# A change to a kernel

A Trainium2 kernel in Tile. Each change is traced through the code before it is run; then its result is given, and at the end why.

## The inputs

From the reference program:

~~~python
D_MODEL = 1024
BATCH = 1
SEQ = 256
DEPTH = 2
CTX_LEN = 256
GRID_W = 64
EPS = 1e-6
N_BRANCH = 4
BRANCH_W = 512
Q_BLOCK = 128
ROPE_BASE = 10000.0
MLA_HEADS = 8
MLA_NOPE = 64
MLA_ROPE = 32
MLA_V = 64
MLA_Q_RANK = 256
MLA_KV_RANK = 128
NA_HEADS = 8
NA_HEAD_DIM = 64
NA_WIN_R = 8
NA_WIN_C = 16
HY_WIDTH = 512
HY_ORDER = 2
HY_SHORT = 3
HY_EMB = 33
HY_FFN = 64
HY_TARGET = 1e-2
HY_FAST_DECAY_PCT = 0.3
HY_SLOW_DECAY_PCT = 1.5
GLA_HEADS = 4
GLA_DK = 64
GLA_DV = 128
GLA_GATE_RANK = 16
GLA_TAU = 16.0
GLA_CHUNK = 64
IN_TOTAL = (MLA_Q_RANK + MLA_KV_RANK + MLA_ROPE + MLA_HEADS * MLA_V
            + 4 * NA_HEADS * NA_HEAD_DIM + (HY_ORDER + 2) * HY_WIDTH
            + 2 * GLA_HEADS * GLA_DK + 2 * GLA_HEADS * GLA_DV + 2 * GLA_GATE_RANK
            + N_BRANCH * D_MODEL)
Z_NAMES = ('mla_z', 'na_z', 'hy_z', 'gla_z')
kernel_name = 'hybrid_parallel_mla_na_hyena_gla'
~~~

The reference program's inputs, by name, type and shape:

~~~text
x: float32 [1, 256, 1024]
c: float32 [1, 1024]
ctx: float32 [1, 256, 1024]
c_ctx: float32 [1024]
ada_w: float32 [2, 1024, 3072]
ada_b: float32 [2, 3072]
pre_g: float32 [2, 1024]
post_g: float32 [2, 1024]
w_in: float32 [2, 1024, 10688]
mla_q_norm: float32 [2, 256]
mla_w_uq: float32 [2, 256, 768]
mla_kv_norm: float32 [2, 128]
mla_w_ukv: float32 [2, 128, 1024]
na_rpb: float32 [2, 8, 15, 31]
hy_conv_w: float32 [2, 3, 1536]
hy_conv_b: float32 [2, 1536]
hy_pe_w1: float32 [2, 33, 64]
hy_pe_b1: float32 [2, 64]
hy_pe_freq: float32 [2, 2, 64]
hy_pe_w2: float32 [2, 64, 64]
hy_pe_b2: float32 [2, 64]
hy_pe_w3: float32 [2, 64, 2048]
hy_skip: float32 [2, 2, 512]
gla_wg2: float32 [2, 2, 16, 256]
gla_bg: float32 [2, 2, 256]
gla_norm: float32 [2, 128]
w_branch: float32 [2, 4, 512, 1024]
w_out: float32 [2, 1024, 1024]
~~~

## The kernel

This version passes the check below. Parts that the changes do not touch are left out, as marked.

~~~python
import math
from contextlib import ExitStack
import numpy as np
import concourse.bass as bass
import concourse.tile as tile
from concourse import mybir
F32 = mybir.dt.float32
F32R = mybir.dt.float32r
U8 = mybir.dt.uint8
AF = mybir.ActivationFunctionType
ALU = mybir.AluOpType
AX = mybir.AxisListType
P = 128
D = 1024
KT = D // P
SEQ = 256
CTX = 256
NTOK = CTX + SEQ
DEPTH = 2
GRID_W = 64
EPS = 1e-6
CHUNK = 64
# ... lines 23 to 36 left out
    for name, at in (
        [(z, _start(z)) for z in Z_NAMES]
        + [(f"na_{c}", _start("na_qkv") + 512 * i) for i, c in enumerate("qkv")]
        + [(f"hy_{c}", _start("hy_proj") + 512 * i) for i, c in enumerate(("x1", "x2", "u"))]
        + [("gla_qk", _start("gla_qk")), ("gla_v", _start("gla_v"))]
        + [(f"merge{i}", _start("merge") + 512 * i) for i in range(8)]
# ... lines 43 to 47 left out
for _n, _c in CHUNKS.items():
    CH_OFF[_n] = _o
    _o += D * len(_c)
W_TOTAL = _o
BY_CHANNEL = Z_NAMES + ("na_q", "na_k", "hy_x1", "hy_x2", "hy_u", "gla_qk")
# ... lines 53 to 59 stand in the diff
def _constants():
    f32 = np.float32
    out = {}
    out["ident"] = np.eye(P, dtype=f32)
    k = np.arange(128)[None, :] + 0.5
    j = np.arange(128)[:, None]
# ... lines 66 to 77 left out
    win = np.exp(-t_norm[:, None] * deltas[None, :]).astype(f32)
# ... lines 79 to 85 left out
    sign = np.repeat(np.array([-1.0, 1.0, -1.0, 1.0]), 8)
    sin = np.concatenate([np.zeros((CTX, 32)), np.sin(a4) * sign]).astype(f32)
    krt = np.stack([cos, sin])
    out["kr_tab"] = np.ascontiguousarray(krt[:, CTX:].reshape(2, 2, P, 32).transpose(2, 1, 0, 3))
    sc = 96.0 ** -0.5
    ev = np.concatenate([np.ones((64, NTOK)), cos.T, sin.T]) * sc
# ... lines 92 to 100 stand in the diff
    return out
def _pieces(w, k, n):
    b, rows, cols = w.shape
    return w.reshape(b, rows // (k * P), k, P, cols // n, n).transpose(0, 4, 1, 3, 2, 5).reshape(b, -1)
def _layout(x, c, ctx, c_ctx, ada_w, ada_b, pre_g, post_g, w_in, mla_q_norm, mla_w_uq, mla_kv_norm, mla_w_ukv, na_rpb,
            hy_conv_w, hy_conv_b, hy_pe_w1, hy_pe_b1, hy_pe_freq, hy_pe_w2, hy_pe_b2, hy_pe_w3, hy_skip, gla_wg2, gla_bg,
            gla_norm, w_branch, w_out):
    L = DEPTH
    f32 = np.float32
# ... lines 110 to 117 stand in the diff
        wi.append(_pieces(w_in[:, :, cols], *((KT, P) if name in BY_CHANNEL else (4, len(cols) // 2))))
    d["w_in"] = np.concatenate(wi, axis=1)
    d["w_branch"] = _pieces(w_branch.reshape(L * 4, 512, D), 4, 256).reshape(L, 4, 4, -1)
    d["w_out"] = _pieces(w_out, 4, 256).reshape(L, 8, -1)
    par = np.zeros((L, P, NPAR), f32)
    def put(name, a):
# ... lines 124 to 129 stand in the diff
    put("conv_b", hy_conv_b.reshape(L, 12, P).transpose(0, 2, 1))
    put("bg", gla_bg.reshape(L, 4, P).transpose(0, 2, 1))
    put("gla_norm", gla_norm[:, :, None])
    put("b1", hy_pe_b1[:, :, None])
    put("f1", hy_pe_freq[:, 0, :, None])
    put("b2", np.concatenate([hy_pe_b2, hy_pe_b2], axis=1)[:, :, None])
# ... lines 136 to 159 left out
    for r in range(2):
        wg[:, 16 * r : 16 * r + 16, r] = gla_wg2[:, r].reshape(L, 16, 2, P)
    d["wg2"] = wg
    return {k: np.ascontiguousarray(v) for k, v in d.items()}
TWO_PI = 2.0 * math.pi
PI_C1 = 6.28125
PI_C2 = float(np.float32(TWO_PI - PI_C1))
# ... lines 167 to 173 stand in the diff
class Block:
    def __init__(self, ctx, tc, dram, out):
        self.tc, self.nc, self.d, self.out = tc, tc.nc, dram, out
        pool = lambda name, bufs, **kw: ctx.enter_context(tc.tile_pool(name=name, bufs=bufs, **kw))
        self.const = pool("const", 1)
# ... lines 179 to 196 stand in the diff
        self.ab = [self.small.tile([P, 2, 2, KT], F32, tag=f"ab{l}", name=f"ab{l}") for l in range(DEPTH)]
    def spawn(self, gen, prio):
        t = Task(gen, prio, self.clock)
        i = len(self.tasks)
        while i and self.tasks[i - 1].prio > prio:
            i -= 1
        self.tasks.insert(i, t)
        return t
    def drive(self):
        while self.tasks:
            go, soon = None, None
            for t in self.tasks:
# ... lines 209 to 212 left out
                if t.ready <= self.clock:
                    go = t
                    break
                soon = t.ready if soon is None else min(soon, t.ready)
            if go is None:
                assert soon is not None, "tasks wait for one another"
# ... lines 219 to 229 left out
    def name(self, base):
        self.n += 1
        return f"{base}_{self.n}"
    def S(self, base="s", shape=(P, 512)):
        return self.s.tile(list(shape), F32, tag="s", name=self.name(base))
    def T(self, base="t", shape=(P, 512)):
        return self.tp.tile(list(shape), F32, tag="t", name=self.name(base))
    def M(self, base):
        return self.mg.tile([P, 2, 512], F32, tag="mg", name=self.name(base))
# ... lines 239 to 243 left out
    def t(self, cols, base="tiny"):
        return self.tiny.tile([P, cols], F32, tag=f"t{cols}", name=self.name(base))
    def ps(self, pool, base, shape=(P, 512)):
        return pool.tile(list(shape), F32, tag="ps", name=self.name(base))
    def mul(self, eng, out, a, b):
        eng.tensor_tensor(out=out, in0=a, in1=b, op=ALU.mult)
    def add(self, eng, out, a, b):
        eng.tensor_tensor(out=out, in0=a, in1=b, op=ALU.add)
    def sub(self, eng, out, a, b):
        eng.tensor_tensor(out=out, in0=a, in1=b, op=ALU.subtract)
    def stt(self, out, a, s, b, op0, op1):
        self.nc.vector.scalar_tensor_tensor(out=out, in0=a, scalar=s, in1=b, op0=op0, op1=op1)
    def ts(self, out, a, s1, op0, s2=None, op1=None, eng=None):
        kw = {} if op1 is None else {"op1": op1}
        (eng or self.nc.vector).tensor_scalar(out=out, in0=a, scalar1=s1, scalar2=s2, op0=op0, **kw)
    def mm(self, out, lhsT, rhs, start=True, stop=True, skip=False, cost=None):
        self.nc.tensor.matmul(out, lhsT, rhs, start=start, stop=stop, skip_group_check=skip)
        if cost is None:
            cols = 1
            for w in rhs.shape[1:]:
                cols *= w
# ... lines 265 to 273 stand in the diff
    def rstd(self, ss, cols, scale=1.0):
        nc = self.nc
        m, r = self.t(cols, "ms"), self.t(cols, "rstd")
        nc.gpsimd.tensor_scalar(out=m, in0=ss, scalar1=scale, scalar2=EPS, op0=ALU.mult, op1=ALU.add)
        nc.gpsimd.tensor_tensor(out=r, in0=m, in1=self.mhalf[:, :cols], op=ALU.pow)
        return r
    def split(self, hi, lo, src, lo_eng=None):
        self.nc.scalar.copy(hi, src)
        self.sub(lo_eng or self.nc.vector, lo, src, hi.bitcast(F32))
    def piece(self, src, k, n, spare=False):
        nc = self.nc
        raw = self.raw.tile([P, 1024], F32, tag="raw", name=self.name("raw"))
        nc.sync.dma_start(raw[:, : k * n], src.rearrange("(p f) -> p f", p=P))
        if spare:
            parts = [[self.s.tile([P, 512], F32R, tag="s", name=self.name("w")) for _ in range(2)] for _ in range(2)]
        else:
            parts = [self.wp.tile([P, 1024], F32R, tag=tag, name=self.name(tag)) for tag in ("wh", "wl")]
            parts = [(t[:, : k * n // 2], t[:, k * n // 2 : k * n]) for t in parts]
        out = []
        for f in range(2):
            hi, lo = (p[f] for p in parts)
            sl = slice(f * k * n // 2, (f + 1) * k * n // 2)
            nc.scalar.copy(hi, raw[:, sl])
            self.sub(nc.vector, lo, raw[:, sl], hi.bitcast(F32))
            out += [[t[:, i * n : i * n + n] for t in (hi, lo)] for i in range(k // 2)]
        return out
# ... lines 300 to 302 left out
    def w_tok(self, l, name, c, n=256):
        return self.rows([self.w_in(l, name, 2 * c + i, 4, n) for i in range(2)])
    @staticmethod
    def rows(halves):
        return sum(halves, []).__getitem__
    def hT(self, s, kt, a, b):
        hi, lo = self.h[s]
        return hi[:, kt, a:b], lo[:, kt, a:b]
    def tok(self, w, lhs, nk, s, base):
        ps = self.ps(self.pmm, base, (P, 2, 256))
        for i in range(2):
            for kt in range(nk):
                self.mm3(ps[:, i, :], lhs(s, kt, i * P, i * P + P), w(kt), kt == 0, kt == nk - 1)
                if kt % 2:
                    yield 0
        return ps
    def proj_chan(self, l, name, ct, streams):
        w = self.w_in(l, name, ct, KT, P)
        ps = self.ps(self.pmm, "pc")
# ... lines 322 to 327 left out
    def setup(self):
        nc, d = self.nc, self.d
        C = self.const
        cc = C.tile([P, KT, 2], F32, tag="cc", name="cc")
        nc.scalar.dma_start(cc, d["cc"])
        self.par = []
        self.mhalf = C.tile([P, 4], F32, tag="mhalf", name="mhalf")
        nc.gpsimd.memset(self.mhalf, -0.5)
        self.ones = C.tile([P, P], F32, tag="ones", name="ones")
        nc.gpsimd.memset(self.ones, 1.0)
        self.sv = C.tile([P, KT, 32], F32, tag="sv", name="sv")
        nc.gpsimd.memset(self.sv, 0.0)
        th = C.tile([P, KT, 2], F32, tag="th", name="th")
        nc.scalar.activation(th, cc, AF.Tanh, scale=0.5)
        self.ts(th, th, 0.5, ALU.mult, 0.5, ALU.add)
        self.mul(nc.vector, self.sv[:, :, 0:2], th, cc)
# ... lines 344 to 350 stand in the diff
            p = C.tile([P, NPAR], F32, tag=f"par{l}", name=f"par{l}")
            nc.scalar.dma_start(p, d["par"][l])
            self.par.append(p)
        self.ident = C.tile([P, P], F32, tag="ident", name="ident")
        nc.scalar.dma_start(self.ident, d["ident"])
        self.dft = C.tile([P, 8, P], F32, tag="dft", name="dft")
    def setup_rest(self):
        nc, d = self.nc, self.d
        C = self.const
        self.kr_tab = C.tile([P, 2, 2, 32], F32, tag="kr_tab", name="kr_tab")
        nc.scalar.dma_start(self.kr_tab, d["kr_tab"])
        self.causal = C.tile([P, 2, P], U8, tag="causal", name="causal")
        c32 = self.T("c32", (P, 2, P))
# ... lines 364 to 427 stand in the diff
        for half in range(2):
            sl = slice(half * 512, half * 512 + 512)
            pg = self.T("pg")
            nc.gpsimd.dma_start(pg, d["post_g"][l : l + 1, sl].to_broadcast([P, 512]))
            for s in streams:
                g = self.S("gate")
# ... lines 434 to 437 left out
    def norm_in(self, l, s, xt, delay=4.0):
        nc = self.nc
        yield delay
        v = 1 - s
        ab = self.ab[l]
        xn = []
        for i in range(2):
            ss = self.t(1, "ss")
            a = [self.T("xn"), self.T("xn")]
            ss2 = self.t(2, "ss2")
            for j in range(2):
                nc.scalar.activation(a[j], xt[j][:, i, :], AF.Square, accum_out=ss2[:, j : j + 1])
            self.add(nc.vector, ss, ss2[:, 0:1], ss2[:, 1:2])
            r = self.rstd(ss, 1, 1.0 / D)
# ... lines 452 to 462 stand in the diff
                for i in range(2):
                    self.tr(ps[:, kk, i * P : i * P + P], xn[i][kt // 4][:, (kt % 4) * P : (kt % 4) * P + P])
            h32 = self.T("h32", (P, 2, 256))
            for kk in range(2):
                a, b = (ab[:, v, i, 2 * q + kk : 2 * q + kk + 1] for i in (1, 0))
                if kk:
                    nc.scalar.activation(h32[:, kk, :], ps[:, kk, :], AF.Identity, scale=a, bias=b)
                else:
                    self.ts(h32[:, kk, :], ps[:, kk, :], a, ALU.mult, b, ALU.add)
            self.split(hi[:, 2 * q : 2 * q + 2, :], lo[:, 2 * q : 2 * q + 2, :], h32, nc.vector if q % 2 else nc.gpsimd)
            self.h[s] = (hi, lo)
            self.hq[s] = q + 1
            yield 1.0
    def sin_of(self, ps, l, bn, fn):
        nc = self.nc
        arg, k, r = (t[:, 0:256] for t in (self.S("arg"), self.S("argk"), self.S("argr")))
        self.ts(arg, ps, self.pp(l, bn), ALU.add, self.pp(l, fn), ALU.mult)
        self.ts(k, arg, 1.0 / TWO_PI, ALU.mult, MAGIC, ALU.add)
        self.ts(k, k, MAGIC, ALU.subtract)
        self.stt(r, k, -PI_C1, arg, ALU.mult, ALU.add)
        self.stt(arg, k, -PI_C2, r, ALU.mult, ALU.add)
        self.stt(r, k, -PI_C3, arg, ALU.mult, ALU.add)
        self.ts(r, r, PI_MAX, ALU.min, -PI_MAX, ALU.max)
        nc.scalar.activation(arg, r, AF.Sin)
        return arg
    def filter_mlp(self, l):
        nc, d = self.nc, self.d
        pos, w = self.S("pos"), self.S("w12")
        nc.scalar.dma_start(pos[:33, 0:256], d["pos"])
        nc.scalar.dma_start(w[:33, 0:64], d["w1"][l])
        nc.scalar.dma_start(w[:64, 64:192], d["w2"][l])
        return pos, w
    def filter_in(self, l, n):
        nc, d = self.nc, self.d
        w3 = []
        for dr in range(2):
            w3.append(self.S("w3"))
            col = (n * 2 + dr) * 512
            nc.sync.dma_start(w3[dr], d["w3"][l, :, col : col + 512])
        skip = self.S("skip")
        nc.scalar.dma_start(skip, d["skip"][l, n : n + 1, :].to_broadcast([P, 512]))
        return skip, w3
    def window(self):
        win = []
        for e in range(2):
            win.append(self.S("win"))
            self.nc.sync.dma_start(win[e], self.d["window"][e])
        return win
    def filters(self, l, loaded=None):
        nc, d = self.nc, self.d
        (pos, w), win, *more = loaded or (self.filter_mlp(l), None)
        yield 4.0
        ps = self.ps(self.pa, "f1")
        self.mm(ps[:64, 0:256], w[:33, 0:64], pos[:33, 0:256])
# ... lines 517 to 519 left out
        ps = self.ps(self.pa, "f2")
        self.mm(ps[:, 0:256], w[:64, 64:192], a1[:64])
        a2 = self.sin_of(ps[:, 0:256], l, "b2", "f2")
        hl = self.small.tile([P, 256], F32R, tag="a2", name=self.name("a2"))
        nc.scalar.copy(hl, a2)
        self.sub(nc.vector, hl[64:128], a2[64:128], hl.bitcast(F32)[64:128])
        a2 = hl.rearrange("p (j e) -> p e j", e=2)
        yield 6.0
        for n in range(2):
            f, ab = {}, {}
            win = win or self.window()
            skip, w3s = more[n] if more else self.filter_in(l, n)
            parts = []
            for dr in range(2):
                w3 = w3s[dr]
                hi, lo = self.F("w3h", F32R, "gh"), self.F("w3l", F32R, "gl")
                nc.scalar.copy(hi, w3)
                nc.gpsimd.memset(lo[64:128].bitcast(F32), 0.0)
                self.sub(nc.vector, lo[:64], w3[:64], hi.bitcast(F32)[:64])
                parts.append((hi, lo))
# ... lines 540 to 582 left out
    def zgate(self, l, name, outs, merge_tiles=False):
# ... lines 584 to 603 left out
        ps = self.ps(self.pa, "sc")
# ... lines 605 to 615 left out
        pp = self.ps(self.pt, "pt", (P, 4, P))
# ... lines 617 to 624 left out
    def attention(self, outs, qk, v, bias, ys, g, ct):
        last = None
        for s in outs:
            nk = 256 if s == 0 else 512
            units, pts = [], []
            for h in range(2):
                pt = [self.T("pt", (P, 2, 256)) for _ in range(nk // 256)]
                for i in range(2):
                    yield lambda: sum(not u.done for u in self.units) < 3
                    q, k = qk(h, s * 256 + i * P, nk)
                    u = self.spawn(self.unit(q, k, nk, bias[h][:, i, :] if s == 1 and bias is not None else None,
                                             [t[:, :, i * P : i * P + P] for t in pt]), 0)
                    self.units = [w for w in self.units if not w.done] + [u]
                    units.append(u)
                    yield 0
                pts.append(pt)
            last = self.spawn(self.values(units, pts, v, ys, g, ct, s), 0)
# ... lines 642 to 649 stand in the diff
                self.mm(py[64 * h : 64 * h + 64, 0:256], v(b, ct * P + 64 * h, ct * P + 64 * h + 64), pts[h][b // 2][:, b % 2, :],
                        b == 0, b == nb - 1, cost=0.22)
        sl = slice(s * 256, s * 256 + 256)
        self.gated(ys, ct, py[:, 0:256], g()[ct][:, sl], sl)
        yield 2.5
    def gated(self, ys, ct, src, g, sl):
        nc = self.nc
# ... lines 657 to 662 stand in the diff
        xt, kr, junk = self.T("xt"), self.T("kr"), self.T("junk")
        ss = self.t(2, "lss")
        if full:
            nc.scalar.activation(junk[:, 0:256], ps[:, 0:256], AF.Square, scale=1.0 / 16, accum_out=ss[:, 0:1])
# ... lines 667 to 681 left out
        sl = slice(tt * P, tt * P + P)
# ... lines 683 to 694 left out
    def mla(self, l, outs, g, ys):
# ... lines 696 to 702 left out
        ks = [self.S("ke"), self.S("ko")]
# ... lines 704 to 707 left out
        for tt in range(4):
# ... lines 709 to 715 left out
        for ct in range(4):
# ... lines 717 to 723 left out
            qs = []
# ... lines 725 to 761 left out
    def na(self, l, outs, qs, ks, v, g, ys):
        nc, d = self.nc, self.d
        for ct in range(4):
            bias = []
            for h in range(2):
                b = self.T("nab", (P, 2, 256))
                nc.gpsimd.dma_start(b, d["na_bias"][l, 2 * ct + h])
                bias.append(b)
            yield lambda: len(ks) > ct
            yield 1.5
            yield from self.attention(outs, lambda h, t0, nk: (qs[ct][h][:, t0 : t0 + P], ks[ct][:, 0:nk]), v, bias, ys, g, ct)
        yield lambda: all(t.done for t in self.pvs)
    def short_conv(self, l, which, ps, ct, outs, keep=False):
# ... lines 775 to 784 left out
    def hyena_in(self, l, name, which, outs, o):
        nc = self.nc
        ys = []
# ... lines 788 to 813 left out
    def hyena(self, l, outs, u, x1, g2, ys):
        nc = self.nc
        for n in range(2):
# ... lines 817 to 821 left out
            for s in outs:
# ... lines 823 to 863 left out
                else:
                    sl = slice(s * 256, s * 256 + 256)
# ... lines 866 to 893 left out
    def gla(self, l, outs, qkv, g, ys):
# ... lines 895 to 924 left out
        ss = {}
        for tt in o:
# ... lines 927 to 929 left out
        for tt in o:
# ... lines 931 to 944 left out
    def gla_dir(self, p, r, outs, la, q, k, v, o):
# ... lines 946 to 975 left out
        ps = self.ps(self.pt, "ktp", (P, 4, P))
        for tt in range(4):
# ... lines 978 to 982 left out
        for par in range(2):
            for c in order[:-1]:
                if c % 2 != par:
                    continue
                rows = slice(64 * par, 64 * par + 64)
# ... lines 988 to 994 left out
        for n, c in enumerate(order[:-1]):
            src = kv[c % 2][:, (c // 2) * P : (c // 2) * P + P]
# ... lines 997 to 1008 left out
        for s in outs:
# ... lines 1010 to 1012 left out
            for i in range(2):
                tt = 2 * s + i
                for h in range(2):
                    self.mm(ps[:, i, h, :], kt_[:, tt * P : tt * P + P], qp[h][:, tt * P : tt * P + P])
            nc.vector.copy_predicated(at.rearrange("p i h t -> p (i h) t"), self.causal[:, r, :].unsqueeze(1).to_broadcast([P, 4, P]),
                                      ps.rearrange("p i h t -> p (i h) t"))
            yield 0.5
# ... lines 1020 to 1026 stand in the diff
                    self.mm(po[:, i, h, :], at[:, i, h, :], v(tt, (2 * p + h) * P, (2 * p + h) * P + P), i == 0 and h == 0, False, skip=True)
            for i in range(2):
                tt = 2 * s + i
                for cc in range(2):
                    c = 2 * tt + cc
# ... lines 1032 to 1035 left out
            for i in range(2):
                dst = o[2 * s + i][:, 2 * p * P : 2 * p * P + 2 * P]
                src = po[:, i].rearrange("p h t -> p (h t)")
# ... lines 1039 to 1043 left out
    def merge_gates(self, l, i, c, outs):
        w = self.w_tok(l, f"merge{2 * i + c // 2}", c % 2)
        gates = {}
        for s in outs:
            ps = yield from self.tok(w, self.hT, KT, s, "pj")
# ... lines 1049 to 1069 stand in the diff
        if s not in mT:
            mT[s] = (self.hp.tile([P, KT, 256], F32R, tag=f"hh{s}", name=self.name("mh")),
                     self.hp.tile([P, KT, 256], F32R, tag=f"hl{s}", name=self.name("ml")))
        hi, lo = mT[s]
        for i in range(2):
            ps = self.ps(self.pt, "mt", (P, 4, P))
            for kk in range(4):
                self.tr(ps[:, kk, :], merged[s, half][:, i, kk * P : kk * P + P])
            hv, lv = hi[:, 4 * half : 4 * half + 4, i * P : i * P + P], lo[:, 4 * half : 4 * half + 4, i * P : i * P + P]
            nc.scalar.activation(hv, ps, AF.Copy, scale=0.25)
# ... lines 1080 to 1143 stand in the diff
        if l == 0:
            self.rest = self.spawn(self.ada_rest(), 2)
        gates = yield from self.gate_list(l, 0, (0, 1), outs)
        yield lambda: mla.done
# ... lines 1148 to 1153 left out
        for c in (2, 3):
            gates = yield from self.gate_list(l, 0, (c,), outs)
            yield from self.merge_list(l, 0, (c,), gates, ys, merged, True)
        ys = self.ytiles()
        box[0], box[1] = ys
        gz["gla"] = yield from self.zgate(l, "gla_z", outs)
        gates = yield from self.gate_list(l, 3, range(4), outs)
# ... lines 1161 to 1172 left out
        gz["na"] = yield from self.zgate(l, "na_z", outs)
        gates = yield from self.gate_list(l, 2, range(4), outs)
        yield lambda: hy.done
        yield from self.merge_list(l, 2, range(4), gates, ysh, merged, False)
        vs = yield from self.tok_values(l, "na_v")
# ... lines 1178 to 1206 stand in the diff
        gates = {}
# ... lines 1208 to 1241 stand in the diff
        self.spawn(layers(), 5)
        with self.tc.manual_schedule(engines={mybir.EngineType.PE}):
            self.drive()
# ... lines 1245 to 1258 left out
~~~

## The check

Each version is built for the chip and then run in the instruction-level simulator with its race detector on. The run must end, and the outputs must be finite and agree with the reference within bounds. A version can fail by a data race, a semaphore race, a deadlock, NaN or inf, wrong values, a read of memory that it has not written, or a refusal by the build. The simulator fills memory that was never written with NaN and refuses most reads of bytes that still belong to an earlier tile. Tile gives a tile its slot at its first write; tiles of one tag take their slots in the order in which the code first writes them, while other ready work may be reordered; a deadlock over slots is found when the kernel is built.

## Change 1, to the kernel above

~~~diff
--- before.py
+++ after.py
@@ -53,7 +53,7 @@
 PAR = {}
 _o = 0
 for _n, _w in (("pre_g", 8), ("q_norm", 2), ("kv_norm", 1), ("conv_w", 36), ("conv_b", 12), ("bg", 4), ("gla_norm", 1),
-               ("b1", 1), ("f1", 1), ("b2", 1), ("f2", 1)):
+               ("b1", 1), ("f1", 1), ("b2", 1), ("f2", 1), ("ada_b", 16), ("sel", 2)):
     PAR[_n] = (_o, _w)
     _o += _w
 NPAR = _o
@@ -92,9 +92,6 @@
     od = np.concatenate([cos.T, sin.T, np.ones((64, NTOK))]) * sc
     out["q_tab"] = np.ascontiguousarray(np.stack([ev, od], axis=1)[:, :, CTX:].astype(f32))
     out["q_ctx"] = np.ascontiguousarray(np.stack([ev, od], axis=1)[:, :, 0].astype(f32))
-    m = np.ones((P, NTOK), f32)
-    m[:, ::CHUNK] = 0
-    out["scan_mask"] = m
     a, b = np.arange(P)[:, None], np.arange(P)[None, :]
     same = a // CHUNK == b // CHUNK
     out["causal"] = np.stack([same & (a <= b), same & (a >= b)], axis=1).astype(f32)
@@ -110,8 +107,8 @@
     d = {}
     d["xin"] = np.concatenate([ctx[0], x[0]], axis=0).reshape(4, P, D)
     d["cc"] = np.stack([c[0].reshape(KT, P).T, c_ctx.reshape(KT, P).T], axis=2)
-    d["ada_w"] = ada_w
-    d["ada_b"] = np.repeat(ada_b.reshape(L, 3, 4, 256), 32, axis=2)
+    d["ada_w"] = ada_w.reshape(L, 2, 4, P, 3, 4, 256).transpose(0, 4, 5, 1, 3, 2, 6)
+    d["gate_b"] = np.stack([ada_b[:, 2 * D :]] * 2, axis=1)
     d["post_g"] = post_g
     wi = []
     for name, cols in CHUNKS.items():
@@ -124,6 +121,8 @@
         o, w = PAR[name]
         par[:, : a.shape[1], o : o + w] = a
     put("pre_g", pre_g.reshape(L, KT, P).transpose(0, 2, 1))
+    put("ada_b", ada_b[:, : 2 * D].reshape(L, 16, P).transpose(0, 2, 1))
+    put("sel", np.stack([(np.arange(P) % 32 == v)[None].repeat(L, 0) for v in range(2)], axis=2))
     put("q_norm", mla_q_norm.reshape(L, 2, P).transpose(0, 2, 1))
     put("kv_norm", mla_kv_norm.reshape(L, 1, P).transpose(0, 2, 1))
     put("conv_w", hy_conv_w.reshape(L, 3 * 12, P).transpose(0, 2, 1))
@@ -167,7 +166,7 @@
 PI_C3 = float(np.float32(TWO_PI - PI_C1 - PI_C2))
 PI_MAX = 3.1415925
 MAGIC = 12582912.0
-ADA_AT, ADA_STEP = (5.5, 30.0), 1.5
+ADA_AT = (6.0, 9.0, 18.0, 21.0, 29.0, 32.0, 35.0, 38.0)
 class Task:
     def __init__(self, gen, prio, ready):
         self.gen, self.prio, self.ready, self.cond, self.done = gen, prio, ready, None, False
@@ -179,18 +178,17 @@
         self.small = pool("small", 1)
         self.hp = pool("hp", 1)
         self.mg = pool("mg", 4)
-        self.raw = pool("raw", 2)
+        self.raw = pool("raw", 3)
         self.wp = pool("wp", 4)
         self.gt = pool("gt", 8)
         self.gy = pool("gy", 4)
         self.s = pool("s", 20)
-        self.tp = pool("tp", 14)
+        self.tp = pool("tp", 15)
         self.tiny = pool("tiny", 6)
         self.dr = pool("dr", 1, space=bass.MemoryType.DRAM)
-        self.pmm = pool("pmm", 3, space=bass.MemoryType.PSUM)
-        self.pa = pool("pa", 2, space=bass.MemoryType.PSUM)
+        self.pmm = pool("pmm", 2, space=bass.MemoryType.PSUM)
+        self.pa = pool("pa", 4, space=bass.MemoryType.PSUM)
         self.pt = pool("pt", 2, space=bass.MemoryType.PSUM)
-        self.py = pool("py", 1, space=bass.MemoryType.PSUM)
         self.n = 0
         self.clock = 0.0
         self.tasks = []
@@ -265,9 +263,9 @@
             cost = cols / 2400 if rhs.dtype == F32R else 4 * max(cols, 64) / 2400
         self.clock += cost
     def mm3(self, out, l, r, start, stop):
-        self.mm(out, l[0], r[0], start=start, stop=False)
-        self.mm(out, l[0], r[1], start=False, stop=False)
-        self.mm(out, l[1], r[0], start=False, stop=stop)
+        self.mm(out, l[0], r[0], start, False, skip=True)
+        self.mm(out, l[0], r[1], False, False, skip=True)
+        self.mm(out, l[1], r[0], False, stop, skip=True)
     def tr(self, out, in_):
         self.nc.tensor.transpose(out, in_, self.ident)
         self.clock += 0.107
@@ -344,7 +342,7 @@
         self.filt = [self.dr.tile([2, 4, P, 512], F32, tag=f"filt{l}", name=f"filt{l}") for l in range(DEPTH)]
         self.gate = [self.dr.tile([2, D], F32, tag=f"gate{l}", name=f"gate{l}") for l in range(DEPTH)]
         self.xres = self.dr.tile([4, P, D], F32, tag="xres", name="xres")
-    def ident_load(self):
+    def load_first(self):
         nc, d = self.nc, self.d
         C = self.const
         for l in range(DEPTH):
@@ -364,64 +362,69 @@
         nc.scalar.dma_start(c32, d["causal"])
         nc.gpsimd.tensor_copy(self.causal, c32)
         self.scan_mask = C.tile([P, NTOK], F32, tag="scan_mask", name="scan_mask")
-        nc.scalar.dma_start(self.scan_mask, d["scan_mask"])
+        nc.gpsimd.memset(self.scan_mask, 1.0)
+        nc.gpsimd.memset(self.scan_mask[:, ::CHUNK], 0.0)
         self.q_ctx = C.tile([P, 2], F32, tag="q_ctx", name="q_ctx")
         nc.scalar.dma_start(self.q_ctx, d["q_ctx"])
     def pp(self, l, name, i=0, rows=P):
         o, _ = PAR[name]
         return self.par[l][:rows, o + i : o + i + 1]
-    def ada_load(self, l, part, kt, first):
-        src = self.d["ada_w"][l, kt * P : (kt + 1) * P, part * D : (part + 1) * D]
-        if not first or part == 0 and kt < 2:
-            r = self.raw.tile([P, D], F32, tag="raw", name=self.name("adaw"))
-            self.nc.sync.dma_start(r, src)
-            return r[:, 0:512], r[:, 512:1024]
-        r = self.wp.tile([P, D], F32, tag=("wh", "wl")[kt % 2], name=self.name("adaw"))
-        self.nc.sync.dma_start(r, src)
-        return r[:, 0:512], r[:, 512:1024]
-    def ada(self, l, part, pieces=None):
-        nc, d = self.nc, self.d
-        rows = self.small.tile([P, 256], F32, tag=f"rows{part}", name=self.name("rows"))
-        nc.gpsimd.dma_start(rows, d["ada_b"][l, part])
-        for kt in range(KT):
-            if pieces:
-                w = pieces[kt]
-                yield max(0.0, ADA_AT[part] + ADA_STEP * kt - self.clock)
-            else:
-                w = self.ada_load(l, part, kt, False)
-                yield 7.0
-            if kt == 0 or not pieces:
-                ps = self.ps(self.pmm if pieces else self.pa, "ada")
-            for j in range(4):
-                self.mm(ps[32 * j : 32 * j + 32, 0:256], self.sv[:, kt, :], w[j // 2][:, (j % 2) * 256 : (j % 2) * 256 + 256],
-                        kt == 0 or not pieces, kt == KT - 1 or not pieces, skip=True, cost=0.16)
-            if kt == KT - 1 or not pieces:
-                self.add(nc.vector, rows, rows, ps[:, 0:256])
-            if not pieces:
-                yield 5.0
+    def ada_load(self, l, part, j, half, tile):
+        self.nc.sync.dma_start(tile, self.d["ada_w"][l, part, j, half].rearrange("p k n -> p (k n)"))
+        return tile
+    def ada_raw(self):
+        return self.raw.tile([P, 1024], F32, tag="raw", name=self.name("adaw"))
+    def ada_mm(self, half, w, ps, start, stop):
+        for g in range(4):
+            self.mm(ps[32 * g : 32 * g + 32, 0:256], self.sv[:, 4 * half + g, :], w[:, g * 256 : g * 256 + 256], start, stop, skip=True, cost=0.13)
+    def ada_sum(self, l, part, j, rows):
+        nc = self.nc
+        o, _ = PAR["sel"]
+        sel = self.par[l][:, o : o + 2]
+        ps = self.ps(self.pt, "adat")
         if part == 2:
-            for v in range(2):
-                for j in range(4):
-                    nc.gpsimd.dma_start(self.gate[l][v, j * 256 : j * 256 + 256], rows[32 * j + v : 32 * j + v + 1, :])
+            self.mm(ps[0:2, 0:256], sel, rows)
+            t = self.T("gb")
+            nc.gpsimd.dma_start(t[0:2, 0:256], self.d["gate_b"][l, :, j * 256 : j * 256 + 256])
+            self.add(nc.vector, t[0:2, 256:512], ps[0:2, 0:256], t[0:2, 0:256])
+            nc.gpsimd.dma_start(self.gate[l][:, j * 256 : j * 256 + 256], t[0:2, 256:512])
             return
-        yield 1.0
-        ps = self.ps(self.pt, "adat")
         for b in range(2):
-            self.tr(ps[:, b * P : b * P + P], rows[:, b * P : b * P + P])
-        view = ps[:, 0:256].rearrange("p (b j w) -> p j b w", b=2, j=4)
-        for v in range(2):
-            dst = self.ab[l][:, v, part, :].rearrange("p (j b) -> p j b", j=4)
-            src = view[:, :, :, v]
-            if part == 0:
-                nc.vector.tensor_copy(dst, src)
-            else:
-                o, w = PAR["pre_g"]
-                pre = self.par[l][:, o : o + w].rearrange("p (j b) -> p j b", j=4)
-                self.stt(dst, src, 1.0, pre, ALU.add, ALU.mult)
-        yield 1.0
+            self.mm(ps[:, 2 * b : 2 * b + 2], rows[:, b * P : b * P + P], sel)
+        dst = self.ab[l][:, :, part, 2 * j : 2 * j + 2]
+        cols = lambda name, i: self.par[l][:, PAR[name][0] + i : PAR[name][0] + i + 2].unsqueeze(1).to_broadcast([P, 2, 2])
+        self.add(nc.vector, dst, ps[:, 0:4].rearrange("p (b v) -> p v b", b=2), cols("ada_b", 8 * part + 2 * j))
+        if part == 1:
+            self.stt(dst, dst, 1.0, cols("pre_g", 2 * j), ALU.add, ALU.mult)
+    def ada_first(self, pieces):
+        for j in range(4):
+            for part in range(2):
+                yield max(0.0, ADA_AT[2 * j + part] - self.clock)
+                ps = self.ps(self.pmm, "ada")
+                for half in range(2):
+                    self.ada_mm(half, pieces[j, part, half], ps, half == 0, half == 1)
+                rows = self.T("rows")
+                self.nc.vector.tensor_copy(rows[:, 0:256], ps[:, 0:256])
+                yield 0.8
+                self.ada_sum(0, part, j, rows[:, 0:256])
+            self.abq[0] = j + 1
     def ada_rest(self):
         for l, part in ((0, 2), (1, 0), (1, 1), (1, 2)):
-            yield from self.ada(l, part)
+            for j in range(4):
+                rows = self.small.tile([P, 256], F32, tag="rows", name=self.name("rows"))
+                for half in range(2):
+                    w = self.ada_load(l, part, j, half, self.ada_raw())
+                    yield 7.0
+                    ps = self.ps(self.pa, "ada")
+                    self.ada_mm(half, w, ps, True, True)
+                    if half:
+                        self.add(self.nc.vector, rows, rows, ps[:, 0:256])
+                    else:
+                        self.nc.vector.tensor_copy(rows, ps[:, 0:256])
+                    yield 5.0
+                self.ada_sum(l, part, j, rows)
+            if l == 1 and part == 1:
+                self.abq[1] = 4
     def gates(self, l, streams):
         nc, d = self.nc, self.d
         out = {s: [] for s in streams}
@@ -452,11 +455,13 @@
             for j in range(2):
                 self.ts(a[j], xt[j][:, i, :], r, ALU.mult)
             xn.append(a)
-        yield lambda: self.ab_done[l]
         hi = self.hp.tile([P, KT, 256], F32R, tag=f"hh{s}", name=self.name("hh"))
         lo = self.hp.tile([P, KT, 256], F32R, tag=f"hl{s}", name=self.name("hl"))
         yield 5.0
         for q in range(4):
+            if self.abq[l] <= q:
+                yield lambda: self.abq[l] > q
+                yield 0.8
             ps = self.ps(self.pt, "ht", (P, 2, 256))
             for kk in range(2):
                 kt = 2 * q + kk
@@ -642,8 +647,8 @@
             self.pvs.append(last)
         return last
     def values(self, units, pts, v, ys, g, ct, s):
-        yield lambda: all(u.done for u in units)
-        py = self.ps(self.py, "y")
+        yield lambda: all(u.done for u in units) and g()
+        py = self.ps(self.pa, "y")
         nb = 2 * len(pts[0])
         for b in range(nb):
             for h in range(2):
@@ -657,6 +662,19 @@
         y = self.T("y32")
         self.mul(nc.vector, y[:, sl], src, g)
         self.split(ys[0][ct][:, sl], ys[1][ct][:, sl], y[:, sl], nc.gpsimd)
+    def latent_in(self, l, ws, streams, outs, lats):
+        ps = {2 * s + i: self.ps(self.pa if s and len(streams) > 1 else self.pmm, "pa") for s in streams for i in range(2)}
+        for q in range(4):
+            for tt in ps:
+                yield lambda: self.hq[tt // 2] > q
+                if q == 0 and tt % 2 == 0:
+                    yield 1.5
+                for a, b in ((0, 224), (224, 448)) if tt // 2 in outs else ((256, 448),):
+                    for kt in (2 * q, 2 * q + 1):
+                        w = [t[:, a % 224 : a % 224 + b - a] for t in ws[1 - a // 224](kt)]
+                        self.mm3(ps[tt][:, a:b], self.hT(tt // 2, kt, tt % 2 * P, tt % 2 * P + P), w, kt == 0, kt == KT - 1)
+        for tt in ps:
+            lats.append(self.spawn(self.latents(l, ps[tt], tt, tt // 2 in outs), 0))
     def latents(self, l, ps, tt, full):
         nc = self.nc
         s = tt // 2
@@ -1020,7 +1038,7 @@
         yield 4.0
         for s in outs:
             at = ats[s]
-            po = self.ps(self.py, "go", (P, 2, 2, P))
+            po = self.ps(self.pa, "go", (P, 2, 2, P))
             for i in range(2):
                 tt = 2 * s + i
                 for h in range(2):
@@ -1049,21 +1067,17 @@
             gates[s] = self.G("gt", (P, 2, 256))
             self.nc.scalar.activation(gates[s], ps, AF.Tanh, scale=0.5)
         return gates
-    def merge(self, l, i, c, gates, ys, merged, first, after=None):
-        nc, d = self.nc, self.d
-        w = self.rows([self.piece(d["w_branch"][l, i, c], 4, 256)])
-        for s in gates:
-            lhs = lambda s, kt, a, b: [y[kt][:, s * 256 + a : s * 256 + b] for y in ys]
-            ps = yield from self.tok(w, lhs, 4, s, "br")
-            dst = merged[s, c // 2][:, :, (c % 2) * 256 : (c % 2) * 256 + 256]
-            g = gates[s]
-            if first:
-                self.stt(dst, g, 1.0, ps, ALU.add, ALU.mult)
-            else:
-                self.stt(g, g, 1.0, ps, ALU.add, ALU.mult)
-                self.add(nc.gpsimd if after is None else nc.vector, dst, dst, g)
-            if after:
-                after(s)
+    def branch_w(self, l, i, c):
+        return self.rows([self.piece(self.d["w_branch"][l, i, c], 4, 256)])
+    def merge_one(self, w, s, c, g, ys, merged, first, eng=None):
+        lhs = lambda s, kt, a, b: [y[kt][:, s * 256 + a : s * 256 + b] for y in ys]
+        ps = yield from self.tok(w, lhs, 4, s, "br")
+        dst = merged[s, c // 2][:, :, (c % 2) * 256 : (c % 2) * 256 + 256]
+        if first:
+            self.stt(dst, g, 1.0, ps, ALU.add, ALU.mult)
+        else:
+            self.stt(g, g, 1.0, ps, ALU.add, ALU.mult)
+            self.add(eng or self.nc.gpsimd, dst, dst, g)
     def turn_merged(self, s, half, merged, mT):
         nc = self.nc
         yield 2.5
@@ -1080,64 +1094,69 @@
             self.stt(lv, ps, 0.25, hv.bitcast(F32), ALU.mult, ALU.subtract)
             yield 0.3
         yield 1.6
-    def project_out(self, l, outs, mT, turns, done):
+    def project_out(self, l, streams, mT, turns, gate):
         nc, d = self.nc, self.d
-        o = {}
-        ss = {(s, i): self.t(4, "pss") for s in outs for i in range(2)}
-        ws = [self.rows([self.piece(d["w_out"][l, 2 * c + i], 4, 256, c > 1) for i in range(2)]) for c in range(4)]
-        for s in outs:
-            for c in range(4):
-                yield lambda: turns[s, 0].done and turns[s, 1].done
-                if c % 2 == 0:
-                    o[s, c // 2] = self.M("o")
-                lhs = lambda s, kt, a, b: [t[:, kt, a:b] for t in mT[s]]
-                ps = yield from self.tok(ws[c], lhs, KT, s, "wo")
-                for i in range(2):
-                    junk = self.T("junk")
-                    nc.scalar.activation(junk[:, 0:256], ps[:, i, :], AF.Square, accum_out=ss[s, i][:, c : c + 1])
-                nc.vector.tensor_copy(o[s, c // 2][:, :, (c % 2) * 256 : (c % 2) * 256 + 256], ps)
-            done(s, [o[s, 0], o[s, 1]], [ss[s, 0], ss[s, 1]])
-    def residual(self, l, s, o, ss, gate):
-        nc, d = self.nc, self.d
-        for i in range(2):
-            tt = 2 * s + i
-            s1 = self.t(1, "ss")
-            nc.vector.tensor_reduce(out=s1, in_=ss[i], axis=AX.X, op=ALU.add)
-            r = self.rstd(s1, 1, 1.0 / D)
-            for half in range(2):
-                sl = slice(half * 512, half * 512 + 512)
-                x = self.T("x")
-                nc.gpsimd.dma_start(x, (d["xin"] if l == 0 else self.xres)[tt][:, sl])
-                y = o[half][:, i, :]
-                self.stt(y, y, r, gate[half], ALU.mult, ALU.mult)
-                self.add(nc.gpsimd if half else nc.vector, y, y, x)
-                if l == DEPTH - 1:
-                    nc.sync.dma_start(self.out[i][:, sl], y)
-                elif s == 1:
-                    nc.gpsimd.dma_start(self.xres[tt][:, sl], y)
+        ws = {c: self.rows([self.piece(d["w_out"][l, 2 * c + i], 4, 256, c > 1) for i in range(2)]) for c in (2, 3, 0, 1)}
+        for s in streams:
+            o = {}
+            for i in range(2):
+                tt = 2 * s + i
+                ss = self.t(2, "pss")
+                x = [self.T("x") for _ in range(2)]
+                for half in range(2):
+                    nc.gpsimd.dma_start(x[half], (d["xin"] if l == 0 else self.xres)[tt][:, half * 512 : half * 512 + 512])
+                if i == 0:
+                    ps = {half: self.ps(self.pmm, "wo") for half in (1, 0)}
+                for step in (0, 1) if i == 0 else ((0, 1),):
+                    for half in (1, 0):
+                        if i:
+                            ps[half] = self.ps(self.pmm, "wo")
+                        for k in (step,) if i == 0 else step:
+                            yield lambda: turns[s, k].done
+                            for c in range(2):
+                                for kt in range(4 * k, 4 * k + 4):
+                                    self.mm3(ps[half][:, c * 256 : c * 256 + 256], [t[:, kt, i * P : i * P + P] for t in mT[s]],
+                                             ws[2 * half + c](kt), kt == 0, kt == KT - 1)
+                                    if kt % 2:
+                                        yield 0
+                        if i == 0 and step == 0:
+                            continue
+                        if i == 0:
+                            o[half] = self.M("o")
+                        junk = self.T("junk")
+                        nc.scalar.activation(junk, ps[half], AF.Square, accum_out=ss[:, half : half + 1])
+                        self.mul(nc.vector, o[half][:, i, :], ps[half], gate[s][half])
+                s1 = self.t(1, "ss")
+                self.add(nc.vector, s1, ss[:, 0:1], ss[:, 1:2])
+                r = self.rstd(s1, 1, 1.0 / D)
+                for half in (1, 0):
+                    sl = slice(half * 512, half * 512 + 512)
+                    y = o[half][:, i, :]
+                    self.stt(y, y, r, x[half], ALU.mult, ALU.add)
+                    if l == DEPTH - 1:
+                        nc.sync.dma_start(self.out[i][:, sl], y)
+                    elif s == 1:
+                        nc.gpsimd.dma_start(self.xres[tt][:, sl], y)
+            if l < DEPTH - 1:
+                self.spawn(self.norm_in(l + 1, s, [o[0], o[1]]), 0)
     def layer(self, l):
         nc, d = self.nc, self.d
         outs = (0, 1) if l < DEPTH - 1 else (1,)
         merged = {}
         self.units, self.pvs = [], []
-        ws = [self.w_tok(l, "A", c, 224) for c in range(2)]
         self.cqT = [self.S("cqT"), self.S("cqT")]
         self.ckvT, self.rotT, self.glrT = self.S("ckvT"), self.S("rotT"), self.S("glrT")
         lats = []
-        for tt in range(4):
-            full = tt // 2 in outs
-            ps = self.ps(self.pmm, "pa")
-            for a, b in ((0, 224), (224, 448)) if full else ((256, 448),):
-                for kt in range(KT):
-                    yield lambda: self.hq[tt // 2] > kt // 2
-                    w = [t[:, a % 224 : a % 224 + b - a] for t in ws[a // 224](kt)]
-                    self.mm3(ps[:, a:b], self.hT(tt // 2, kt, tt % 2 * P, tt % 2 * P + P), w, kt == 0, kt == KT - 1)
-            lats.append(self.spawn(self.latents(l, ps, tt, full), 0))
+        ws = [self.w_tok(l, "A", c, 224) for c in (1, 0)]
+        for g in ((0, 1),) if l == 0 else ((1,), (0,)):
+            a = self.spawn(self.latent_in(l, ws, g, outs, lats), 0)
+            if g[0] in outs:
+                yield lambda: a.done
         gz = {}
         ys = self.ytiles()
         def start_mla():
-            yield lambda: all(t.done for t in lats)
-            yield from self.mla(l, outs, lambda: gz["mla"], ys)
+            yield lambda: len(lats) == 4 and all(t.done for t in lats)
+            yield from self.mla(l, outs, lambda: gz.get("mla"), ys)
         mla = self.spawn(start_mla(), 1)
         gz["mla"] = yield from self.zgate(l, "mla_z", outs, True)
         qkv = yield from self.gla_in(l, outs)
@@ -1178,29 +1197,22 @@
         qs, ks = [], []
         ysn = self.ytiles()
         self.units, self.pvs = [], []
-        na = self.spawn(self.na(l, outs, qs, ks, vs, lambda: gz["na"], ysn), 1)
+        na = self.spawn(self.na(l, outs, qs, ks, vs, lambda: gz.get("na"), ysn), 1)
         yield from self.na_qk(l, outs, qs, ks)
         gates = yield from self.gate_list(l, 1, range(4), outs)
         yield lambda: na.done
         mT, turns = {}, {}
         gate = self.gates(l, outs)
-        yield from self.merge_list(l, 1, (0,), gates, ysn, merged, False)
-        for half in range(2):
-            def after(s):
-                turns[s, half] = self.spawn(self.turn_merged(s, half, merged, mT), 0)
-            yield from self.merge_list(l, 1, (2 * half + 1,), gates, ysn, merged, False, after)
-            if half == 0:
-                yield from self.merge_list(l, 1, (2,), gates, ysn, merged, False)
+        wb = [self.branch_w(l, 1, c) for c in range(4)]
+        for s in outs[::-1]:
+            for c in range(4):
+                yield from self.merge_one(wb[c], s, c, gates[c][s], ysn, merged, False, nc.vector)
+                if c % 2:
+                    turns[s, c // 2] = self.spawn(self.turn_merged(s, c // 2, merged, mT), 0)
         if l == 0:
             yield lambda: self.rest.done
-            self.ab_done[1] = True
         self.h, self.hq = {}, [0, 0]
-        self.norms = []
-        def done(s, o, ss):
-            self.residual(l, s, o, ss, gate[s])
-            if l < DEPTH - 1:
-                self.norms.append(self.spawn(self.norm_in(l + 1, s, o), 0))
-        yield from self.project_out(l, outs, mT, turns, done)
+        yield from self.project_out(l, outs[::-1], mT, turns, gate)
         if l == 0:
             self.spawn(self.filters(1), 2)
     def gate_list(self, l, i, cs, outs):
@@ -1208,34 +1220,42 @@
         for c in cs:
             gates[c] = yield from self.merge_gates(l, i, c, outs)
         return gates
-    def merge_list(self, l, i, cs, gates, ys, merged, first, after=None):
+    def merge_list(self, l, i, cs, gates, ys, merged, first):
         for c in cs:
-            yield from self.merge(l, i, c, gates[c], ys, merged, first, after)
+            w = self.branch_w(l, i, c)
+            for s in gates[c]:
+                yield from self.merge_one(w, s, c, gates[c][s], ys, merged, first)
     def main(self):
         nc, d = self.nc, self.d
         self.setup()
-        self.h, self.hq = {}, [0, 0]
-        self.ab_done = [False, False]
+        self.h, self.hq, self.abq = {}, [0, 0], [0, 0]
         loaded = [self.filter_mlp(0)]
-        self.ident_load()
-        pieces = [[self.ada_load(0, 0, kt, True) for kt in range(KT)]]
-        loaded += [self.window(), self.filter_in(0, 0), self.filter_in(0, 1)]
-        nc.sync.dma_start(self.dft, d["dft"])
+        self.load_first()
+        pieces = {}
+        def ada(j, alloc):
+            for part in range(2):
+                for half in range(2):
+                    pieces[j, part, half] = self.ada_load(0, part, j, half, alloc(half))
+        early = lambda half: self.wp.tile([P, 1024], F32, tag=("wh", "wl")[half], name=self.name("adaw"))
+        ada(0, early)
         xt = {}
         for s in range(2):
             for j in range(2):
                 xt[s, j] = self.M("x0")
                 nc.sync.dma_start(xt[s, j], d["xin"][2 * s : 2 * s + 2, :, j * 512 : j * 512 + 512].rearrange("t p n -> p t n"))
-        pieces.append([self.ada_load(0, 1, kt, True) for kt in range(KT)])
-        def first_ada():
-            for part in range(2):
-                yield from self.ada(0, part, pieces[part])
-                if part == 0:
-                    self.setup_rest()
-            self.ab_done[0] = True
-        self.spawn(first_ada(), 0)
+        ada(1, early)
+        loaded += [self.window(), self.filter_in(0, 0), self.filter_in(0, 1)]
+        nc.sync.dma_start(self.dft, d["dft"])
+        def later():
+            yield 8.0
+            for j in (2, 3):
+                ada(j, lambda half: self.ada_raw())
+            yield from self.ada_first(pieces)
+            self.setup_rest()
+        self.spawn(later(), 0)
+        for s in range(2):
+            self.spawn(self.norm_in(0, s, [xt[s, 0], xt[s, 1]], 12.0), 0)
         self.spawn(self.filters(0, loaded), 1)
-        self.norms = [self.spawn(self.norm_in(0, s, [xt[s, 0], xt[s, 1]], 20.0), 0) for s in range(2)]
         def layers():
             for l in range(DEPTH):
                 yield from self.layer(l)
~~~

### Trace

1. Hunks, in order.
 - `PAR`: adds `ada_b` (16 columns) and `sel` (2).
 - `_constants`: `scan_mask` leaves the inputs.
 - `_layout`: `ada_w` re-tiled; `gate_b` replaces the `ada_b` input; `put("ada_b")`, `put("sel")`.
 - `ADA_AT`: eight times instead of two and a step.
 - Pools: `raw` 2→3, `tp` 14→15, `pmm` 3→2, `pa` 2→4, `py` removed.
 - `mm3`: `skip=True` on all three matmuls.
 - `ident_load` becomes `load_first`; `scan_mask` by two memsets.
 - `ada_*`: rewritten by column block `j`, `part`, `half`; PSUM from `pmm` (first) or `pa` (rest), sums in `pt`.
 - `norm_in`: gates each `q` on `abq[l]`.
 - `values` and `po`: `py` becomes `pa`.
 - `latent_in`: new task; PSUM from `pmm` and `pa`.
 - `merge_one`, `branch_w`, `project_out`, `layer`, `main`: loops reordered, `residual` folded in.

2. Layout of `ada_w`. `reshape(L, 2, 4, P, 3, 4, 256)` gives (L, half, g, p, part, j, n); `transpose(0, 4, 5, 1, 3, 2, 6)` gives (L, part, j, half, p, g, n). `ada_load` indexes `[l, part, j, half]`, leaving (p, 4, 256) = 1024 columns, the tile's width. `self.sv[:, 4 * half + g, :]` pairs with `w[:, g * 256 : ...]`, and row 4·half+g of 128-row blocks is what the reshape put there. Indices agree.

3. Does `ada_sum` add the right rows? `ada_mm` puts group g at partitions 32g..32g+31, and `sv` has 32 columns, zero beyond the first two. `sel[p, v]` is 1 where p % 32 == v, so contraction over partitions sums the four groups for v. Both halves accumulate in `ada_first` (`half == 0, half == 1`) or are added into `rows` in `ada_rest`. Block b gives columns 2b+v, viewed as `p v b`, written to `[:, :, part, 2j:2j+2]`. The bias index 8·part+2j+b matches 16 columns over 2·D. The values are right, and `sel` lives in `par`, loaded by `load_first` before use.

4. PSUM budget: pmm 2 + pa 4 + pt 2 = 8 banks; the Trainium skill's PSUM page gives 8 banks of 2 KiB per partition. It fits exactly. SBUF: `raw` adds 4096 bytes, `tp` 2048, `par` 2·18·4 = 144, while three `rows` tags become one. The total cannot be formed from the printed lines.

5. The startup order on PE. Tasks spawned: `later` (prio 0), two `norm_in` (prio 0, delay 12), `filters` (prio 1, first `yield 4.0`), `layers` (prio 5). At clock 0 the first four all yield a delay, so `layers` runs: `w_tok` for c = 1, 0, then spawns `latent_in(l, ws, (0, 1), ...)` at prio 0, behind `later` and the norms, and waits for `a.done`. `latent_in` waits for `hq[0] > 0`.

6. Weight slots: `early` takes all 4 `wh` and 4 `wl` slots (j = 0, 1). The four A pieces then need those slots back. Piece 3 (c = 0, first half) needs slot 3, released by ada j=1 part 0. Is a latent matmul that reads piece 3 placed on PE before that ada? `later` reaches j=1 part 0 at clock 18 (`ADA_AT[2]`). The norms start at 12, `yield 5.0` to 17, four transposes (0.43), `hq[0] = 1`; `latent_in` then does `yield 1.5`, hence not before about 18.9. `later` stands first in the list, so j=1 part 0 precedes. Piece 4 (slot 4, j=1 part 1) is read first at q = 2, later still. That suspicion closes.

7. `raw` slots: A takes raw 1–4, then eight ada tiles for j = 2, 3 rotate through 3 slots. Each ada tile is released by its own `ada_mm`, in j order, as the DMAs are written. This chain advances as long as the ada matmuls do.

8. PSUM slots in the same window. `ada_first` does `ps = self.ps(self.pmm, "ada")` for each of eight (j, part) pairs. `latent_in` does `self.ps(self.pa if s and len(streams) > 1 else self.pmm, "pa")`: for streams (0, 1), s = 1 goes to `pa`, and s = 0 gives two tiles, tt 0 and tt 1, in `pmm`. `pmm` now has 2 slots. How long do tt 0 and tt 1 live? They are first written at q = 0 and accumulate through q = 3; only then does `self.spawn(self.latents(...))` produce the readers that release them.

9. Run it by clock. `later` wakes at 8: j0p0 takes slot 0, copied to `rows`. j0p1 at about 9–10 takes slot 1, copied. `abq[0] = 1`. At 17 norm q = 0 runs for both streams. At 18 j1p0 takes a slot (to about 19.04, then `yield 0.8`). The norms at q = 1 find `abq[0] <= 1` and wait. At about 19.4 `latent_in` passes its delay: tt 0, q = 0 writes its `pmm` tile, 12 matmuls of 224 columns, about 1.1. `later` then issues the j1p0 sum in `pt` and waits until 21. tt 1, q = 0 writes the other `pmm` slot once j1p0's copy frees it. Both slots now belong to tt 0 and tt 1.

10. Next, j1p1 (`ADA_AT[3]` = 21) asks for a `pmm` tile. Its first write is `ada_mm`, needing the release of tt 0 or tt 1. That release needs their q = 1, 2, 3 matmuls, guarded by `yield lambda: self.hq[tt // 2] > q`. `hq = 2` needs norm q = 1, which needs `abq[0] > 1`, set by `self.abq[0] = j + 1` only after j1p1's sum is issued. The driver is only a trace-time clock, so it issues everything; but PE order is fixed by `manual_schedule(engines={mybir.EngineType.PE})`: j1p1 stands ahead of the q = 1 latent matmuls. The first waits on a slot that only the later ones can free.

11. Could small clock differences rescue it? Unprinted `filters` lines may shift the clock, since a prio-1 chunk can run past 18. But `latent_in` starts 1.5 after q = 0, while `later` still has several 0.8 yields through j = 1..3. For safety all eight ada pairs would have to precede tt 1's first write, with j3p1 due at 38. Even delaying tt 1 past j1p1 only moves the block to j2p0. More than that, tt 0 and tt 1 cannot finish before j3 in any order, because q = 3 needs `abq[0] = 4`. So once both are open, the next ada has no slot.

12. Remaining places, briefly. `pa` holds tt 2 and tt 3 in 2 of 4 slots, leaving 2 for `filters`. In `project_out`, the 16 spare `s` tiles plus 4 gates make 20, equal to the pool. `o[half]` in both halves is written before `norm_in` takes it. Applying the gate before `r` leaves the product unchanged apart from rounding. `gz.get` with `and g()` waits for the gate list. `turns[s, k].done` still guards reads of `mT`.

13. Weighing: arithmetic and indices hold. The fault met first is a slot cycle in `pmm`: two latent accumulators occupy both banks for the whole q loop while the ada matmuls that the loop waits for need a `pmm` bank, with PE order fixed. The expected failure is a deadlock found at the build. The main uncertainty is the unprinted part of `drive` and of `filters`, and an unknown SBUF total.

Verdict before the run: it deadlocks (chance of passing: 8 in 100).

### Result

The version deadlocked.

~~~text
DeadlockException: Deadlock detected!
Tile adaw_50_232 (needed by I-233, InstDMACopy from kernel.py::373) is waiting for a slot of tag 'raw' of pool 'raw' (bufs=3); all of that tag's slots are held by adaw_48_228, adaw_49_230, raw_37_202.
Tile wh_38_204 (needed by I-206, InstTensorCopy from kernel.py::294) is waiting for a slot of tag 'wh' of pool 'wp' (bufs=4); all of that tag's slots are held by adaw_13_150, wh_29_180, wh_32_188, wh_35_196.
Tile ada_106_416 (needed by I-417, InstMatmult from kernel.py::258) is waiting for a slot of tag 'ps' of pool 'pmm' (bufs=2); all of that tag's slots are held by pa_40_210, pa_41_211.
If the tiles on a line above must be live at the same time, raise bufs= for their tag or give some of them another tag.
  line 1275, in kernel: with tile.TileContext(nc, schedule_with_timeline_sim=True) as tc:
~~~

## Trying a fix

Steps 8 to 10 found it: `ada_106_416` needs `pmm`, held by `pa_40_210` and `pa_41_211`; `wh_38_204` and `adaw_50_232` queue behind it. `latent_in` for stream 0 of layer 1 can crowd `pmm` likewise, and interleaved `start` flags in one bank, there and in `project_out`, drop partial sums.

~~~diff
--- before.py
+++ after.py
@@ -401,5 +401,5 @@
             for part in range(2):
                 yield max(0.0, ADA_AT[2 * j + part] - self.clock)
-                ps = self.ps(self.pmm, "ada")
+                ps = self.ps(self.pt, "ada")
                 for half in range(2):
                     self.ada_mm(half, pieces[j, part, half], ps, half == 0, half == 1)
@@ -664,5 +664,5 @@
         self.split(ys[0][ct][:, sl], ys[1][ct][:, sl], y[:, sl], nc.gpsimd)
     def latent_in(self, l, ws, streams, outs, lats):
-        ps = {2 * s + i: self.ps(self.pa if s and len(streams) > 1 else self.pmm, "pa") for s in streams for i in range(2)}
+        ps = {2 * s + i: self.ps(self.pmm if s == streams[0] and s in outs else self.pa, "pa") for s in streams for i in range(2)}
         for q in range(4):
             for tt in ps:
@@ -673,5 +673,5 @@
                     for kt in (2 * q, 2 * q + 1):
                         w = [t[:, a % 224 : a % 224 + b - a] for t in ws[1 - a // 224](kt)]
-                        self.mm3(ps[tt][:, a:b], self.hT(tt // 2, kt, tt % 2 * P, tt % 2 * P + P), w, kt == 0, kt == KT - 1)
+                        self.mm3(ps[tt][:, a:b], self.hT(tt // 2, kt, tt % 2 * P, tt % 2 * P + P), w, kt == 0 and a != 224, kt == KT - 1)
         for tt in ps:
             lats.append(self.spawn(self.latents(l, ps[tt], tt, tt // 2 in outs), 0))
@@ -1117,5 +1117,5 @@
                                 for kt in range(4 * k, 4 * k + 4):
                                     self.mm3(ps[half][:, c * 256 : c * 256 + 256], [t[:, kt, i * P : i * P + P] for t in mT[s]],
-                                             ws[2 * half + c](kt), kt == 0, kt == KT - 1)
+                                             ws[2 * half + c](kt), kt == 0 and c == 0, kt == KT - 1)
                                     if kt % 2:
                                         yield 0
~~~

The printed `pt` tiles of this window are filled and read in one step, so `ada` can rotate there while both latent tiles stay open. Bank counts are unchanged. One `start` per bank leaves the second column range's bits clear, so it overwrites first and then adds, as `po` already does. Left-out `filters` lines may hold `pa` or `pt` slots, the SBUF total is unknown, and another slot cycle may have been hidden, so the odds are moderate. Chance of passing: 62 in 100.

The patched version deadlocked.

~~~text
DeadlockException: Deadlock detected!
Tile ha_2070_11386 (needed by I-11387, InstTensorTensor from kernel.py::249) is waiting for a slot of tag 'gl' of pool 'gy' (bufs=4); all of that tag's slots are held by gl_1773_10297, gl_1774_10298, gl_1775_10299, hd_2046_11327.
Tile gh_1772_10296 (needed by I-11546, InstTensorCopy from kernel.py::279) is waiting for a slot of tag 'gh' of pool 'gy' (bufs=4); all of that tag's slots are held by gh_1769_10293, gh_1770_10294, gh_1771_10295, hd_2069_11378.
Tile wh_2137_11928 (needed by I-11930, InstTensorCopy from kernel.py::294) is waiting for a slot of tag 'wh' of pool 'wp' (bufs=4); all of that tag's slots are held by wh_2114_11775, wh_2118_11809, wh_2122_11843, wh_2125_11851.
[cut]
~~~

### A second try, on top of the first

The first fault is gone: no `pmm` line shows, and another deadlock it hid appears; the message is cut. `gl_1773` to `gl_1775` and `gh_1769` to `gh_1771` are three outputs in each tag of four-slot `gy`, likely `ytiles` of layer 1, open until the branch merge. `hd_2046` and `hd_2069` hold the fourth slots and `ha_2070` needs another; they are likely the half sums of `filters(1)`, whose printed `w3h` and `w3l` use these tags. `gh_1772` waits behind `hd_2069`, so neither side finishes; `wh_2137` is likely queued behind. The change's early latents start `mla`, priority 1, while `filters(1)`, priority 2, still runs. A repair must keep the two uses apart. Waiting in `start_mla` does so without more space, and `filters(1)` precedes the waiter.

~~~diff
--- before.py
+++ after.py
@@ -1156,5 +1156,5 @@
         ys = self.ytiles()
         def start_mla():
-            yield lambda: len(lats) == 4 and all(t.done for t in lats)
+            yield lambda: len(lats) == 4 and all(t.done for t in lats) and (l == 0 or self.filt1.done)
             yield from self.mla(l, outs, lambda: gz.get("mla"), ys)
         mla = self.spawn(start_mla(), 1)
@@ -1215,5 +1215,5 @@
         yield from self.project_out(l, outs[::-1], mT, turns, gate)
         if l == 0:
-            self.spawn(self.filters(1), 2)
+            self.filt1 = self.spawn(self.filters(1), 2)
     def gate_list(self, l, i, cs, outs):
         gates = {}
~~~

With the wait, `mla` of layer 1 first writes its outputs after `filters(1)` has issued its last use of `gy`, so each has four slots in turn. `layers` goes on through its projections and stops only at `mla.done`, and layer 0 is untouched. The wait rests on left-out lines: the `ha` and `hd` tiles might belong to `hyena`, or `gla_in` might hold slots that `filters(1)` needs. Later faults may still be hidden. Chance of passing: 60 in 100.

The patched version passed the check.

The run confirms that no slot cycle is left and that values agree; it was not run on a chip. That `ha` and `hd` belong to `filters(1)` was a guess at left-out lines. The wait orders more than needed: all of layer 1's `mla` loses its overlap with `filters(1)`. `layers` "stops only at `mla.done`" is false: `hy.done` and `na.done` stop it too. No run tested the `start` hunks or the layer 1 pool choice alone.

## Why change 1 failed

A tile waits until a slot of its tag is released, as the messages show. A tile that stays open across a task's waits must therefore not hold the last slot that its own producer needs.

In the kernel before change 1 `norm_in` waited for `self.ab_done[l]`, so every ada matmul of layer 0's parts 0 and 1 came before any latent accumulator opened.

The second fault follows the same rule between two tasks. The second message names tiles and not tasks. On the reading that the passing wait supports, each task keeps slots of the same two `gy` tags while asking for one more, and neither releases any until it gets it. Nothing printed ordered `filters(1)` before `mla` in layer 1. Before the change the latent matmuls stood in `layers` at priority 5, behind `filters(1)` at priority 2. That likely let the filters finish first, a protection by clock and not by a wait.

On a chip. The build stops while the instructions are being ordered, so no program exists and nothing reaches a chip.

The trace in hindsight. The verdict of a deadlock was right, by the true cause: steps 8 to 10 decide it and hold. The trace did not look at `gy`, where the second slot cycle lay.

One step is false. Step 13 says "arithmetic and indices hold". In `latent_in` both column ranges of a full tile share one bank, and each starts with `kt == 0`, now interleaved over `q`. The Trainium skill's PSUM page says that such a start clears the whole bank's written bits in the quadrants it writes, so range (0, 224) would overwrite its partial sum at `q = 1`. `project_out` does the same with `c`, for both values of `i`, since `c` runs inside the loop over `k` each time. The patched version starts once per bank; no run reached values with the old flags, so that fault was read from the code and not shown.

Steps 6 and 9 took clock times with `drive` partly left out. The first message settles the `pmm` cycle. The SBUF total that step 4 left open fits in the patched version, which changes no SBUF pool.

To carry over. When a change makes accumulators wait between steps for a producer, check that the producer's own PSUM tiles do not come from the pool the accumulators fill, and that groups interleaved in one bank and the same 32-partition quadrants do not each start with a clearing matmul. When it moves a task earlier, check which tags that task shares with tasks that may still be running.
